# A change to a kernel

A Trainium2 kernel in raw Bass. Each change is traced through the code before it is run; then its result is given, and at the end why.

## The inputs

From the reference program:

~~~python
D_MODEL = 2048
BATCH = 1
SEQ = 256
DEPTH = 1
DEC_BATCH = 8
DEC_SEQ = 8
PAST_LEN = 2048
PAGE_SIZE = 128
HEAD_DIM = 128
CONV_WIDTH = (D_MODEL * 3) // 8
POOL_WIDTH = D_MODEL // 4
CHUNK_WIDTH = D_MODEL - CONV_WIDTH - POOL_WIDTH
CONV_K = 3
CHUNK = 128
N_CHUNK_HEADS = CHUNK_WIDTH // HEAD_DIM
POOL_WINDOWS = (2, 4, 8, 16)
N_POOL_GROUPS = len(POOL_WINDOWS)
POOL_GROUP_DIM = POOL_WIDTH // N_POOL_GROUPS
POOL_BUF = max(POOL_WINDOWS) - 1
IN_WIDTH = 3 * CONV_WIDTH + 2 * CHUNK_WIDTH + POOL_WIDTH
N_EXPERT_GROUPS = 4
EXPERTS_PER_GROUP = 4
N_EXPERTS = N_EXPERT_GROUPS * EXPERTS_PER_GROUP
TOP_K_EXPERT = 2
D_EXPERT = D_MODEL // 4
ALPHA = (2 * DEPTH) ** 0.25
BETA = (8 * DEPTH) ** -0.25
LN_EPS = 1e-5
kernel_name = "hybrid_conv_chunkmlp_pool_hmoe_step"
_drawn_inputs = setup_inputs
def setup_inputs(seed: int = 0) -> dict:
    key = jax.random.key(seed)
    ks = jax.random.split(key, 26)
    f = jnp.float32
    nrm = lambda k, s: jax.random.normal(k, s, f)
    return {
        "x_prompt": nrm(ks[0], (BATCH, SEQ, D_MODEL)),
        "x_sample": nrm(ks[1], (DEC_BATCH, DEC_SEQ, D_MODEL)),
        "state_conv": nrm(ks[2], (DEPTH, DEC_BATCH, CONV_K - 1, CONV_WIDTH)),
        "state_pool": nrm(ks[3], (DEPTH, DEC_BATCH, POOL_BUF, POOL_WIDTH)),
        "w_in": nrm(ks[4], (DEPTH, D_MODEL, IN_WIDTH)) * D_MODEL ** -0.5,
        "conv_w": nrm(ks[5], (DEPTH, CONV_K, CONV_WIDTH)) * CONV_K ** -0.5,
        "sgu_ln_g": 1.0 + 0.1 * nrm(ks[6], (DEPTH, CHUNK_WIDTH)),
        "sgu_ln_b": 0.01 * nrm(ks[7], (DEPTH, CHUNK_WIDTH)),
        "sgu_w": nrm(ks[8], (DEPTH, N_CHUNK_HEADS, CHUNK, CHUNK)) * CHUNK ** -0.5,
        "sgu_b": 1.0 + 0.1 * nrm(ks[9], (DEPTH, N_CHUNK_HEADS, CHUNK)),
        "pool_w": nrm(ks[10], (DEPTH, N_POOL_GROUPS, POOL_GROUP_DIM, POOL_GROUP_DIM)) * POOL_GROUP_DIM ** -0.5,
        "pool_scale": 1.0 + 0.1 * nrm(ks[11], (DEPTH, POOL_WIDTH)),
        "w_out": nrm(ks[12], (DEPTH, D_MODEL, D_MODEL)) * (D_MODEL ** -0.5 * BETA),
        "ln1_g": 1.0 + 0.1 * nrm(ks[13], (DEPTH, D_MODEL)),
        "ln1_b": 0.01 * nrm(ks[14], (DEPTH, D_MODEL)),
        "router_group_w": nrm(ks[15], (DEPTH, D_MODEL, N_EXPERT_GROUPS)) * D_MODEL ** -0.5,
        "router_group_b": 0.01 * nrm(ks[16], (DEPTH, N_EXPERT_GROUPS)),
        "router_expert_w": nrm(ks[17], (DEPTH, D_MODEL, N_EXPERTS)) * D_MODEL ** -0.5,
        "router_expert_b": 0.01 * nrm(ks[18], (DEPTH, N_EXPERTS)),
        "expert_w_gate": nrm(ks[19], (DEPTH, N_EXPERTS, D_MODEL, D_EXPERT)) * D_MODEL ** -0.5,
        "expert_w_up": nrm(ks[20], (DEPTH, N_EXPERTS, D_MODEL, D_EXPERT)) * D_MODEL ** -0.5,
        "expert_w_down": nrm(ks[21], (DEPTH, N_EXPERTS, D_EXPERT, D_MODEL)) * (D_EXPERT ** -0.5 * BETA),
        "ln2_g": 1.0 + 0.1 * nrm(ks[22], (DEPTH, D_MODEL)),
        "ln2_b": 0.01 * nrm(ks[23], (DEPTH, D_MODEL)),
    }
def setup_inputs(seed=0):
    import zlib
    import numpy as np
    out = dict(_drawn_inputs(seed))
    spreads = {}
    factors = {'sgu_ln_b': 5.804,
     'ln1_b': 3.563,
     'router_group_b': 8.0,
     'router_expert_b': 14.886,
     'ln2_b': 5.779}
    for name, (base, spread) in spreads.items():
        noise = np.random.default_rng([zlib.crc32(name.encode()), seed]).standard_normal(out[name].shape)
        drawn = base * np.exp(spread * noise) if base else spread * noise
        out[name] = __import__('jax').numpy.asarray(drawn.astype(out[name].dtype))
    for name, factor in factors.items():
        out[name] = (out[name] * factor).astype(out[name].dtype)
    return out
~~~

## The kernel

This version passes the check below. Parts that the changes do not touch are left out, as marked.

~~~python
import concourse.bass as bass
from concourse import mybir
FP32 = mybir.dt.float32
F32R = mybir.dt.float32r
INT32 = mybir.dt.int32
ALU = mybir.AluOpType
ACT = mybir.ActivationFunctionType
AXX = mybir.AxisListType.X
P = 128
ALPHA = 2 ** 0.25
EPS = 1e-5
class Tally:
    def __init__(self, sem):
        self.sem, self.value, self.base, self.per = sem, 0, 0, None
    def inc(self, instruction):
        instruction.then_inc(self.sem, 1)
        self.value = self.value + 1
        self.base += 1
        return self.value
    def enter(self, turn, per):
        self.start, self.per = self.base, per
        self.value = self.base + turn * per
    def leave(self, turns):
        assert self.base - self.start == self.per, (self.base - self.start, self.per)
        self.base = self.value = self.start + self.per * turns
def hybrid_trunk_kernel(nc, x_prompt, x_sample, state_conv, state_pool, w_in, conv_w, sgu_ln_g,
# ... lines 27 to 30 left out
    D = x_prompt.shape[2]
    SEQ = x_prompt.shape[1]
    NB, NT = x_sample.shape[0:2]
    NTOK = SEQ + NB * NT
    TILES = [(0, P), (P, P), (SEQ, NTOK - SEQ)]
    KT = D // P
    CONV = state_conv.shape[3]
    POOL = state_pool.shape[3]
    CHW = D - CONV - POOL
    CT, HT, PT = CONV // P, CHW // P, POOL // P
    PBUF = state_pool.shape[2]
    NG, NE = rg_w.shape[2], re_w.shape[2]
    EG = NE // NG
    F = w_gate.shape[3]
    FT = F // P
    GW = 2 * P
    CK = 8
    CH = CK * GW
    RING = 3
    G_P, G_V, G_U, G_H, G_C, G_B, G_O = 0, 2, 5, 8, 11, 14, 17
    G_END = G_O + D // GW
# ... lines 52 to 57 left out
    USE = {name: n for n, name in enumerate(uses)}
    USE_O = len(uses)
    C = 64
    HD = D // 2
    HK = KT // 2
    FH = F // 2
    PAIRS = 4
    UNITS = PAIRS + FT // 2
    SLOTS = 9
    FIRST = 11
    EARLY = 5
    RP = 32
    RQ = P // RP
    NR = NG + NE
    BIG = 512.0
    KB = 1024
    base = (nc.sbuf_base + 63) // 64 * 64
    def at(name, offset, shape, dt=FP32):
        return nc.alloc_sbuf_tensor_at(name, shape, dt, offset=base + offset, align_bytes=4)
    RAW0 = 0
    X_ALL = RAW0 + 48 * KB
    TOK0 = X_ALL + 32 * KB
    T0 = TOK0 + 24 * KB
    XA = T0 + 24 * KB
    XT_B = KT * NTOK * 4
    YT_HI0, YT_LO0 = XA + 2 * XT_B, XA + 3 * XT_B
    MISC = XA + 4 * XT_B + 6 * KB
# ... lines 85 to 87 left out
    gu_w = [at(f"gu_w{s}", slot_at[s], [P, 2, CH]) for s in range(FIRST)]
    down_w = [at(f"down_w{s}", slot_at[s], [P, 2, D]) for s in range(FIRST)]
    aln_g = at("aln_g", RAW0 + 16 * KB, [P, D])
    aln_b = at("aln_b", RAW0 + 24 * KB, [P, D])
# ... lines 92 to 99 left out
    ROW = NTOK * 4
    ZW = 2 + SEQ + NB * (2 + NT)
    PW = PBUF + SEQ + NB * (PBUF + NT)
# ... lines 103 to 130 left out
    LATE = XA + 24 * KB
# ... lines 132 to 140 left out
    CO = MISC + PT * ROW
    ident = at("ident", CO, [P, P])
    before = at("before", CO + 512, [P, P], F32R)
# ... lines 144 to 154 left out
    NAT = X_ALL + XT_B
# ... lines 156 to 165 left out
    G0 = YT_HI0
    xT = at("xT", G0, [P, PAIRS, 4, C])
    y_hi = at("y_hi", G0 + 8 * KB, [P, HD], F32R)
    group_slot = at("group_slot", G0 + 12 * KB, [P, 3, P], F32R)
    gated = at("gated", G0 + 13 * KB + 512, [P, EG, 2, C])
    placeT = at("placeT", G0 + 15 * KB + 512, [P, EG, P], F32R)
    y_lo = at("y_lo", G0 + 17 * KB + 512, [P, HD], F32R)
    aT = at("aT", MISC, [P, FT // 2, 2, C])
    a_sb = at("a_sb", G0 + 4 * KB, [C, F])
    order = at("order", MISC + KB, [P, EG, P])
# ... lines 176 to 178 left out
    member = at("member", CO + 2640, [P, 3, NR], F32R)
    last_aT = at("last_aT", G0 + 13 * KB + 512, [P, FT // 2, 2, C])
    last_hi = at("last_hi", G0, [P, HD], F32R)
    last_lo = at("last_lo", G0 + 8 * KB, [P, HD], F32R)
    all_silu = at("all_silu", MISC - 16 * KB, [P, F])
    all_act = at("all_act", MISC - 14 * KB, [P, F])
    all_actT = at("all_actT", MISC - 12 * KB, [P, FT, P])
    small = [MISC + 576]
    def little(name, shape, dt=FP32):
        n = 4
        for d in shape[1:]:
            n *= d
        t = at(name, small[0], shape, dt)
        small[0] += n
        assert small[0] <= CO
        return t
    LG = NG + 1
    FACTS = 3 + 2 * EG
# ... lines 197 to 209 left out
    rest = little("rest", [P, 3, NE])
    ahead = little("ahead", [P, 3, NE])
    small[0] = max(small[0], MISC + 3 * KB)
    facts = little("facts", [P, 3, NG, FACTS])
    group_rank = little("group_rank", [P, 3, NG])
    token_i = little("token_i", [P, 3], INT32)
    token = little("token", [P, 3])
    number = little("number", [P, 4], F32R)
    gbT = little("gbT", [P, 2, 2, HK])
    norm_bias = little("norm_bias", [P, 3])
    count_max = little("count_max", [P, 1])
    fullest = little("fullest", [P, 2], INT32)
    row = [little(f"row{g}", [P, 1], INT32) for g in range(NG)]
    sample_row = [little(f"sample_row{g}", [P, 1], INT32) for g in range(NG)]
    in_prompt = little("in_prompt", [P, 1])
    zstats = little("zstats", [P, 4, 6])
    zmv = little("zmv", [P, 2])
    zrstd = little("zrstd", [P, 1])
    spare = little("spare", [P, 1])
    row_no = little("row_no", [P, 1])
    fits = little("fits", [P, 1])
    one_of = little("one_of", [16, 16], F32R)
    ps = nc.alloc_psum_tensor("ps", [P, 8, 512], FP32)
    S = nc.alloc_semaphore
    act_step = S("act_step")
    raw_full = [S(f"raw_full{s}") for s in range(3)]
    unit_full = [S(f"unit_full{s}") for s in range(FIRST)]
    ring_used = S("ring_used")
    hi_ready, lo_ready = S("hi_ready"), S("lo_ready")
    first_half = S("first_half")
    w_used = S("w_used")
    x_in = [S(f"x_in{i}") for i in range(3)]
    pool_const = S("pool_const")
    par_in = S("par_in")
    sgu_in = S("sgu_in")
    bias_in = S("bias_in")
    state_in = S("state_in")
    tb_full = [S(f"tb_full{b}") for b in range(2)]
    tb_free = [S(f"tb_free{b}") for b in range(2)]
    x_full, xhi_ready, xlo_ready = S("x_full"), S("xhi_ready"), S("xlo_ready")
    pair_free = [S(f"pair_free{k}") for k in range(3)]
    dve_step = S("dve_step")
    yhi_ready, ylo_ready = S("yhi_ready"), S("ylo_ready")
    diff_ready, z_ready = S("diff_ready"), S("z_ready")
    var_ready, std_ready, vn_ready = S("var_ready"), S("std_ready"), S("vn_ready")
    gb_in = S("gb_in")
    small_out = S("small_out")
    copy_out = S("copy_out")
    sp_turns = S("sp_turns")
    rw_in = S("rw_in")
    gb_nat_in = S("gb_nat_in")
    rw_ready, sums_ready, both_made = S("rw_ready"), S("sums_ready"), S("both_made")
    norm_ready = S("norm_ready")
    x_whole, zt_ready, zt_used = S("x_whole"), S("zt_ready"), S("zt_used")
    rows_made, rows_read, rows_seen, first_column = S("rows_made"), S("rows_read"), S("rows_seen"), S("first_column")
# ... lines 265 to 273 left out
    order_ready, gated_ready = S("order_ready"), S("gated_ready")
    first_made, group0_ready, told_ready = S("first_made"), S("group0_ready"), S("told_ready")
    gatedT_full, gatedT_ready = S("gatedT_full"), S("gatedT_ready")
    xT_full, xT_ready = S("xT_full"), S("xT_ready")
# ... lines 278 to 293 left out
    z_dram = nc.dram_tensor("z_rows", (NTOK, D), FP32).ap()
    def tb(n):
        return n % 2, n // 2 + 1
    def wait_read(eng, *names):
        for name in names:
            b, full = tb(USE[name])
            eng.wait_ge(tb_free[b], full)
    def wait_group_read(eng, g):
        eng.wait_ge(pair_free[g % 3], g // 3 + 1)
    win_v = w_in[0].rearrange("(t p) n -> p t n", p=P)
    wout_v = w_out[0].rearrange("(j p) n -> p j n", p=P)
    COL_P, COL_V = 3 * CONV + 2 * CHW, 3 * CONV + CHW
    x_tiles = [x_prompt[0, 0:P, :], x_prompt[0, P:SEQ, :], x_sample.rearrange("b t d -> (b t) d")]
    HALF_O = (1, 0)
    ROWB, LGB = 6, 7
    def wait_alone(eng, sem, value, turns):
        eng.wait_ge(sem, value)
        eng.sem_inc(turns, 1)
    def small_inputs(sp):
        sp.dma_start(par_nat[0:3 * CT, :], conv_w[0].rearrange("k (j p) -> (k j) p", p=P))\
           .then_inc(par_in, 16)
        sp.dma_start(par_nat[3 * CT:3 * CT + PT, :], pool_scale[0].rearrange("(j p) -> j p", p=P))\
           .then_inc(par_in, 16)
        sp.dma_start(poolw[:, :, :], pool_w[0].rearrange("g c d -> c g d")).then_inc(par_in, 16)
        sp.dma_start(sconv_nat[:, :], state_conv[0].rearrange("b r c -> (b r) c")).then_inc(state_in, 16)
        sp.dma_start(spool_nat[:, :], state_pool[0].rearrange("b r c -> (b r) c")).then_inc(state_in, 16)
        sp.dma_start(ws_nat[:, :, :], sgu_w[0].rearrange("h t s -> t h s")).then_inc(sgu_in, 16)
        sp.wait_ge(pool_const, 5)
        for b in range(NB):
            sp.dma_start(wsb_nat[NT * b:NT * (b + 1), :, NT * b:NT * (b + 1)],
                          sgu_w[0][:, 0:NT, 0:NT].rearrange("h t s -> t h s")).then_inc(sgu_in, 16)
        sp.dma_start(sg_g[:, :], sgu_ln_g[0:1, :].to_broadcast([P, CHW])).then_inc(gb_in, 16)
        sp.dma_start(sg_b[:, :], sgu_ln_b[0:1, :].to_broadcast([P, CHW])).then_inc(gb_in, 16)
        sp.dma_start(new_pool_sample[0][:, 0:PBUF - NT, :], state_pool[0][:, NT:PBUF, :])\
           .then_inc(copy_out, 16)
    gate_v = w_gate[0].rearrange("e (h p c) f -> p e h c f", h=2, c=HK)
    up_v = w_up[0].rearrange("e (h p c) f -> p e h c f", h=2, c=HK)
    down_v = w_down[0].rearrange("e (s p j) d -> p e s j d", s=2, j=2)
    ORDER = [(0, u) for u in range(PAIRS)]
    for e in range(1, NE):
        ORDER += [(e, u) for u in range(PAIRS)] + [(e - 1, u) for u in range(PAIRS, UNITS)]
    ORDER += [(NE - 1, u) for u in range(PAIRS, UNITS)]
    AT = {unit: i for i, unit in enumerate(ORDER)}
    DMAS = [2 if u < PAIRS and (e == 0 or (e, u) == (1, 0)) else 1 for e, u in ORDER]
    def slot(i):
        return i if i < FIRST else (i - FIRST) % SLOTS
    def all_in(i):
        return 16 * sum(DMAS[n] for n in range(i + 1) if slot(n) == slot(i))
    def units_used(i):
        return i - FIRST + 1 if i < FIRST + SLOTS else i - SLOTS + 1
    def load_half(sp, i, n):
        e, u = ORDER[i]
        s, h, c = slot(i), u // 2, 4 * (u % 2)
        src = (gate_v, up_v)[n]
        if e:
            src, c = gate_v, 4 * n
        sp.dma_start(gu_w[s][:, n, :].rearrange("p (c f) -> p c f", c=4), src[:, e, h, c:c + 4, :])\
          .then_inc(unit_full[s], 16)
    def sp_program(sp):
        def load_x(i):
            m = TILES[i][1]
            sp.dma_start(tok[0:m, i, :], x_tiles[i]).then_inc(x_in[i], 16)
        load_x(0)
        load_x(1)
        load_x(2)
        for c in range(2 * G_O):
            if c == 3:
                small_inputs(sp)
            if c >= RING:
                sp.wait_ge(w_used, c - RING + 1)
            g, h = c // 2, c % 2
            col = COL_P + GW * g if g < G_V else COL_V - CONV * ((g - G_V) // 3) + GW * ((g - G_V) % 3)
            sp.dma_start(raw[c % 3][:, :].rearrange("p (t n) -> p t n", t=CK),
                         win_v[:, CK * h:CK * h + CK, col:col + GW]).then_inc(raw_full[c % 3], 16)
# ... lines 368 to 409 left out
    def group_products(pe, g, acts, halves, turn=0, turns_at=0, wait_half=None, between=None,
# ... lines 411 to 413 left out
        if free:
            pe.wait_ge(*free)
        elif g >= 3:
            pe.wait_ge(pair_free[pair], g // 3 + turn * (turns_at // 3))
        for n in range(2):
            if n and wait_half:
                pe.wait_ge(*wait_half)
            k = (2 * g + n) % 3
            pe.wait_ge(lo_ready, 2 * g + n + 1 + turn * (2 * turns_at))
            wh = w_hi[k][:, :].rearrange("p (t n) -> p t n", t=CK)
            wl = w_lo[k][:, :].rearrange("p (t n) -> p t n", t=CK)
            if n and by_column:
                for f in range(2):
                    out, col = ps[:, 2 * pair + f, 0:NTOK], slice(P * f, P * (f + 1))
                    for t in range(CK):
# ... lines 429 to 431 left out
                        last = pe.matmul(out, wl[:, t, col], hi[:, kt, :], start=False, stop=(t == CK - 1))
                    last.then_inc(w_used if f else first_column, 1)
                continue
            for t in range(CK):
                kt = CK * halves[n] + t
                for f in range(2):
                    out = ps[:, 2 * pair + f, 0:NTOK]
                    col = slice(P * f, P * (f + 1))
                    pe.matmul(out, wh[:, t, col], hi[:, kt, :], start=(n == 0 and t == 0), stop=False)
                    pe.matmul(out, wh[:, t, col], lo[:, kt, :], start=False, stop=False)
                    last = pe.matmul(out, wl[:, t, col], hi[:, kt, :], start=False,
                                     stop=(n == 1 and t == CK - 1))
                if t == CK - 1:
                    last.then_inc(w_used, 1)
                if between:
                    between(CK * n + t)
    def first_products(pe):
        hi, lo = xT_hi, xT_lo
        pe.wait_ge(xlo_ready, 12)
        for n in range(2):
            wh = w_hi[n][:, :].rearrange("p (t n) -> p t n", t=CK)
            wl = w_lo[n][:, :].rearrange("p (t n) -> p t n", t=CK)
            if n == 0:
                pe.wait_ge(first_half, 1)
            else:
                pe.wait_ge(hi_ready, n + 1)
            for t in range(CK):
                if n == 0 and t == CK // 2:
                    pe.wait_ge(hi_ready, 1)
                kt = CK * n + t
                for f in range(2):
                    out, col = ps[:, f, 0:NTOK], slice(P * f, P * (f + 1))
                    pe.matmul(out, wh[:, t, col], hi[:, kt, :], start=(n == 0 and t == 0), stop=False)
                    pe.matmul(out, wh[:, t, col], lo[:, kt, :], start=False, stop=False)
            pe.wait_ge(lo_ready, n + 1)
            for t in range(CK):
                kt = CK * n + t
                for f in range(2):
                    out, col = ps[:, f, 0:NTOK], slice(P * f, P * (f + 1))
                    last = pe.matmul(out, wl[:, t, col], hi[:, kt, :], start=False,
                                     stop=(n == 1 and t == CK - 1))
            last.then_inc(w_used, 1)
    def pe_mixer(pe):
        def bank_of(n, add=0):
            b, full = tb(n)
            if n >= 2:
                pe.wait_ge(tb_free[b], full - 1 + add)
            return b, ps[:, TB0 + b, :]
# ... lines 480 to 491 left out
        X, Y = (xT_hi, xT_lo), (yT_hi, yT_lo)
# ... lines 493 to 546 left out
        def mix_head(h):
            b, bank = bank_of(USE[f"mix{h}"])
            head = slice(P * h, P * (h + 1))
            for c in range(2):
                pe.matmul(bank[:, P * c:P * (c + 1)], vtok[:, c, head], wsT[:, h, :], start=True, stop=True)
            pe.matmul(bank[:, SEQ:NTOK], vtok[0:64, 2, head], wsbT[:, h, :], start=True, stop=True)\
              .then_inc(tb_full[b], 1)
        def heads_between(k):
            if k == 0:
                pe.wait_ge(vn_ready, 3)
            if k % 2 == 0 and k // 2 < HT:
                mix_head(k // 2)
        group_products(pe, 7, X, (0, 1), between=heads_between)
# ... lines 560 to 569 left out
        def route(tiles):
            for kt in tiles:
                j = kt % RQ
                last = pe.matmul(ps[RP * j:RP * (j + 1), LGB, 0:NTOK], rw[:, kt, :], zt[kt // 2 % 3][:, kt % 2, :],
                                 start=(kt < RQ), stop=(kt >= KT - RQ))
            return last
        def rows_of(k, columns):
            for f in columns:
                pe.wait_ge(zt_ready, k + 1 + (f if k == 7 else 0))
                if f == 0:
                    if k == 0:
# ... lines 581 to 619 left out
    def split_hi(act, c, turn=0, per=0):
        k = c % 3
        act.wait_ge(raw_full[k], 16 * (c // 3 + 1) + turn * (16 * per // 3))
        if c >= RING:
            act.wait_ge(w_used, c - RING + 1 + turn * per)
        act.activation(w_hi[k][:, :], raw[k][:, :], ACT.Copy).then_inc(hi_ready, 1)
    def split_lo(dve, c, turn=0, per=0):
        k = c % 3
        if c == 0:
            dve.wait_ge(first_half, 1)
        dve.wait_ge(hi_ready, c + 1 + turn * per)
        dve.tensor_tensor(w_lo[k][:, :], raw[k][:, :], w_hi[k][:, :].bitcast(FP32), ALU.subtract)\
           .then_inc(lo_ready, 1)
    def copy_rows(act, k):
        act.wait_ge(rows_made, k + 1)
        if k == 1:
            act.wait_ge(sums_ready, 2)
        if k >= 2:
            act.wait_ge(z_stored[k % 2], 32 * (k // 2))
            act.wait_ge(rows_seen, k - 1)
        part = z_part[k % 2]
        act.activation(part[:, 0:2, :], ps[:, ROWB, :].rearrange("p (i c) -> p i c", i=2), ACT.Copy).then_inc(rows_read, 1)
        for f in range(2):
            act.activation(part[0:64, 2, P * f:P * (f + 1)], ps[64 * f:64 * (f + 1), 2 * ((G_O + k) % 3), NTOK:NTOK + P],
                           ACT.Copy).then_inc(rows_read, 1)
    def store_rows(act, k):
        act.wait_ge(rows_read, 3 * (k + 1))
        col, part = slice(GW * k, GW * (k + 1)), z_part[k % 2]
        act.dma_start(z_dram[0:SEQ, col].rearrange("(i p) c -> p i c", p=P), part[:, 0:2, :]).then_inc(z_stored[k % 2], 16)
        act.dma_start(z_dram[SEQ:NTOK, col], part[0:64, 2, :]).then_inc(z_stored[k % 2], 16)
    def act_mixer(act):
        def copy_use(name, out, in_of):
            b, full = tb(USE[name])
            act.wait_ge(tb_full[b], full)
            act.activation(out, in_of(ps[:, TB0 + b, :]), ACT.Copy).then_inc(tb_free[b], 1)
        def copy_group(g, out):
            pair = g % 3
            act.wait_ge(w_used, 2 * g + 2)
            act.activation(out, ps[:, 2 * pair:2 * pair + 2, 0:NTOK], ACT.Copy)\
               .then_inc(pair_free[pair], 1)
        def y_hi(first, n):
            act.activation(yT_hi[:, first:first + n, :], tmp[:, 0:n, :], ACT.Copy).then_inc(yhi_ready, 1)
# ... lines 662 to 671 left out
        def sample_new(g2, width, hist):
            return g2.rearrange("p j (b t) -> p j b t", b=NB)[:, :, :, hist:hist + NT]
        for g in range(G_O + 1):
            if g > 0:
                split_hi(act, 2 * g)
            if g == 2:
                copy_use("par", parT[:, :], lambda bank: bank[:, 0:3 * CT + PT])
                for j in range(PT):
# ... lines 680 to 682 left out
                    act.activation(out[:, :, 0:PBUF],
                                   ps[:, TB0 + b, P * j:P * j + NB * PBUF].rearrange("p (b t) -> p b t", b=NB),
                                   ACT.Copy).then_inc(tb_free[b] if j == PT - 1 else act_step, 1)
                copy_use("sconv", zstate[:, :, :],
                         lambda bank: bank[:, 0:CT * 2 * NB].rearrange("p (j c) -> p j c", j=CT))
# ... lines 688 to 691 left out
            if g in (1, 2):
# ... lines 693 to 701 left out
                for f in range(2):
                    out = pext[:, 2 * k + f, PBUF + SEQ:PW].rearrange("p (b t) -> p b t", b=NB)
                    last = act.activation(out[:, :, PBUF:PBUF + NT],
                                          ps[:, 2 * k + f, SEQ:NTOK].rearrange("p (b t) -> p b t", b=NB),
                                          ACT.Copy)
                    last.then_inc(pair_free[k] if f else act_step, 1)
            if g == 3:
                wait_read(act, f"pool{PT - 2}", f"pool{PT - 1}")
# ... lines 710 to 771 left out
    def dve_mixer(dve):
        steps = Tally(dve_step)
        def link(instruction):
            dve.wait_ge(dve_step, steps.inc(instruction))
        def y_lo(first, n, count):
            dve.wait_ge(yhi_ready, count)
            dve.tensor_tensor(yT_lo[:, first:first + n, :], tmp[:, 0:n, :],
                              yT_hi[:, first:first + n, :].bitcast(FP32), ALU.subtract)\
               .then_inc(ylo_ready, 1)
            dve.wait_ge(ylo_ready, count)
        def norm_scale():
            dve.tensor_scalar(vstd[:, :], vmv[:, :, 1], EPS, None, ALU.add).then_inc(var_ready, 1)
# ... lines 784 to 796 left out
        def samples(t, j, hist):
            return t[:, j, hist + SEQ:].rearrange("p (b t) -> p b t", b=NB)
        def new(t):
            return t[:, SEQ:NTOK].rearrange("p (b t) -> p b t", b=NB)
        for g in range(G_O + 1):
# ... lines 802 to 814 left out
            if g == 2:
# ... lines 816 to 819 left out
                for n, dst in enumerate((sum_a, sum_b, sum_a, sum_b)):
# ... lines 821 to 837 left out
                    if n < PT - 1:
                        link(last)
                    else:
                        last.then_inc(diff_ready, 1)
                    src = dst
# ... lines 843 to 932 left out
        def router_weights():
# ... lines 934 to 938 left out
            for k, to in enumerate((rw, rwb)):
                part = gb_nat[:, k, :].unsqueeze(2)
                for col, n, w in ((0, NG, rg_nat), (NG, NE, re_nat)):
                    last = dve.tensor_tensor(to[:, :, col:col + n], w[:, :, :], part.to_broadcast([P, KT, n]), ALU.mult)
                    if k == 0:
                        last.then_inc(rw_ready, 1)
                    else:
                        steps.inc(last)
            dve.wait_ge(dve_step, steps.value)
# ... lines 948 to 955 left out
        def make_zt(k, columns=slice(0, 2)):
            pair = (G_O + k) % 3
            if k == 0:
                dve.wait_ge(x_whole, 4)
                dve.wait_ge(w_used, 2 * G_O)
            if k >= 3:
                dve.wait_ge(zt_used, (k - 3) // 2 + 1)
            a, b = columns.start, columns.stop
            last = dve.scalar_tensor_tensor(out=zt[k % 3][:, columns, :], in0=x_all[:, 2 * k + a:2 * k + b, :],
                                            scalar=ALPHA, in1=ps[:, 2 * pair + a:2 * pair + b, 0:NTOK],
                                            op0=ALU.mult, op1=ALU.add)
            last.then_inc(zt_ready, 1)
        def row_sums(k):
            part = z_part[k % 2]
            dve.wait_ge(rows_read, 3 * k + 1)
            for i in range(2):
                steps.inc(dve.bn_stats(xstats[:, i, k, :], part[:, i, :]))
            dve.wait_ge(rows_read, 3 * k + 3)
            dve.bn_stats(xstats[0:64, 2, k, :], part[0:64, 2, :]).then_inc(rows_seen, 1)
        for k in range(8):
# ... lines 976 to 980 left out
            if k < 7:
                dve.wait_ge(w_used, c)
                make_zt(k)
            else:
                dve.wait_ge(both_made, 1)
                link(dve.tensor_copy(both[:, :, :].rearrange("p k n -> p (k n)"), ps[:, 3, 0:2 * NR]))
# ... lines 987 to 1000 left out
        dve.wait_ge(std_ready, 2)
        link(dve.reciprocal(vrstd[:, :], vrstd[:, :]))
        dve.scalar_tensor_tensor(out=norm_bias[:, :], in0=vmv[:, :, 0], scalar=-1.0, in1=vrstd[:, :],
                                 op0=ALU.mult, op1=ALU.mult).then_inc(norm_ready, 1)
        dve.wait_ge(norm_ready, 1)
        return steps, link
    y_tiles = [y_prompt[0, 0:P, :], y_prompt[0, P:SEQ, :], y_sample.rearrange("b t d -> (b t) d")]
    ACC, Y, GU, MS, COUNTS, INFO = 0, 4, 6, 7, 4, 5
    FILLS = 4
    Z_BANKS = (0, 1, 2, 3, 6, 7)
    SPREAD = {(3, 0): 0, (3, 1): 1, (3, 2): 2, (4, 0): 3, (4, 2): 4, (5, 0): 5, (5, 1): 6, (5, 2): 7}
    def where(e):
        return e // EG, e % EG
    def fill_bank(e, j):
        return j if e == 0 else MS
    def sp_experts(sp):
        for i in range(EARLY, len(ORDER)):
            e, u = ORDER[i]
            s = slot(i)
            if i == EARLY:
                sp.wait_ge(w_used, CHUNKS1 - 2)
            elif i == EARLY + 1:
                sp.wait_ge(zt_ready, 7)
            elif i == EARLY + 2:
                sp.wait_ge(w_used, CHUNKS1 - 1)
            elif i == EARLY + 3:
                sp.wait_ge(w_used, CHUNKS1)
            elif i == EARLY + 4:
                sp.wait_ge(group0_ready, 1)
            if i >= FIRST:
                sp.wait_ge(ring_used, units_used(i))
            if u < PAIRS:
                sp.dma_start(gu_w[s][:, :, :].rearrange("p g c -> p (g c)"),
                             (gate_v, up_v)[u % 2][:, e, u // 2, :, :].rearrange("p c f -> p (c f)"))\
                  .then_inc(unit_full[s], 16)
            else:
                sp.dma_start(down_w[s][:, :, :].rearrange("p j d -> p (j d)"),
                             down_v[:, e, u - PAIRS, :, :].rearrange("p j d -> p (j d)"))\
                  .then_inc(unit_full[s], 16)
    def sp_finish(sp):
        sp.wait_ge(out_done, 32 * NG)
        sp.wait_ge(copy_out, 16)
        sp.wait_ge(small_out, 16 * (4 + NB))
    def pool_experts(pool):
        pool.wait_ge(ylo_ready, 7)
        for k, src in enumerate((ln1_g, ln1_b)):
            pool.dma_start(gbT[:, k, :, :], src[0].rearrange("(h p c) -> p h c", h=2, c=HK))\
                .then_inc(gbT_in, 16)
        pool.iota(token_i[:, :], [[P, 3]], base=-int(BIG), channel_multiplier=1).then_inc(pool_const, 1)
        pool.affine_select(out=earlier[:, :, :], in_=ones[:, 0:16].bitcast(FP32).rearrange("p (j i) -> p j i", j=4),
                           compare_op=ALU.is_gt, fill=0.0, base=0, pattern=[[1, 4], [-1, 4]],
                           channel_multiplier=0).then_inc(pool_const, 1)
        pool.wait_ge(pool_const, 13)
        pool.tensor_copy(token[:, :], token_i[:, :]).then_inc(pool_const, 1)
        pool.memset(lgT[:, NTOK:3 * P], 0.0).then_inc(lgT_pad, 1)
        pool.wait_ge(z_stored[0], 32 * 4)
        pool.wait_ge(z_stored[1], 32 * 4)
        def gather(g):
            pool.wait_ge(xg_zero, g % 2 + 1)
            pool.wait_ge(rows_ready, g + 1)
            pool.indirect_dma_start(
                out=xg[g % 2][:, :], out_offset=None, in_=z_dram,
                in_offset=bass.IndirectOffsetOnAxis(ap=row[g][:, 0:1], axis=0),
                bounds_check=NTOK - 1, oob_is_err=False).then_inc(gathered, 16)
        def scatter(g):
            pool.wait_ge(z_normed, g + 1)
            pool.indirect_dma_start(
                out=y_prompt[0], out_offset=bass.IndirectOffsetOnAxis(ap=row[g][:, 0:1], axis=0),
                in_=xg[g % 2][:, :], in_offset=None,
                bounds_check=SEQ - 1, oob_is_err=False).then_inc(out_done, 16)
            pool.indirect_dma_start(
                out=y_tiles[2], out_offset=bass.IndirectOffsetOnAxis(ap=sample_row[g][:, 0:1], axis=0),
                in_=xg[g % 2][:, :], in_offset=None,
                bounds_check=NTOK - SEQ - 1, oob_is_err=False).then_inc(out_done, 16)
        gather(0)
        gather(1)
        pool.wait_ge(ring_used, FIRST)
        for n, src in enumerate((ln1_g, ln1_b, ln2_g, ln2_b)):
            pool.dma_start(ln_nat[4 * n:4 * n + 4, :], src[0].rearrange("(q c) -> q c", q=4)).then_inc(ln_nat_in, 16)
# ... lines 1080 to 1084 left out
    def keep_busy(pe, n):
        for _ in range(n):
            pe.matmul(ps[:, 2, :], before[:, :], ones[:, :].unsqueeze(1).to_broadcast([P, 4, P]), start=True, stop=True)
# ... lines 1088 to 1095 left out
        def places_of(bank, cols, done):
            out = ps[:, bank, 0:3 * NR].rearrange("p (i n) -> p i n", i=3)[:, :, cols]
            pe.matmul(out, before[:, :], member[:, :, cols], start=True, stop=False)
            pe.matmul(out[:, 1:3, :], ones[:, :], member[:, 0:2, cols], start=False, stop=False)
            pe.matmul(out[:, 2:3, :], ones[:, :], member[:, 0:1, cols], start=False, stop=True).then_inc(done, 1)
# ... lines 1101 to 1117 left out
    def pe_experts(pe):
        def info(g, n, done):
            for i, (t0, m) in enumerate(TILES):
                last = pe.matmul(ps[:, INFO, 0:n], group_slot[0:m, i, :].bitcast(FP32), facts[0:m, i, g, 0:n],
                                 start=(i == 0), stop=(i == 2))
            last.then_inc(done, 1)
        def fill(e, j):
# ... lines 1125 to 1131 left out
            for c in range(4):
                col = HD * (j // 2) + 4 * (j % 2) + c
                last = pe.transpose(ps[:, fill_bank(e, j), P * c:P * (c + 1)],
                                    xg[g % 2][:, col:HD * (j // 2 + 1):HK], order[:, k, :])
            last.then_inc(xT_full, 1)
        def spread(e, j):
            n = SPREAD[e, j]
            pe.wait_ge(y_ready, e - 1)
            pe.wait_ge(ln_spread, n) if n else pe.wait_ge(ln_lo_ready, 1)
            if (e, j) == (4, 2):
                pe.wait_ge(told_ready, 3)
            for q in range(2):
                r = 2 * n + q
                one = one_of[:, r:r + 1].to_broadcast([16, P])
                pe.matmul(ps[:, Y + q, :], one, ln_hi[:, :], start=True, stop=False)
                last = pe.matmul(ps[:, Y + q, :], one, ln_lo[:, :], start=False, stop=True)
            last.then_inc(ln_made, 1)
        def weights_back(g):
            pe.wait_ge(gated_ready, g + 1)
            pe.wait_ge(xT_ready, FILLS * (EG * g + 3))
            for k in range(EG):
                last = pe.transpose(ps[:, MS, P * k:P * (k + 1)],
                                    gated[:, k, :, :].rearrange("p h s -> p (h s)"), ident[:, :])
            last.then_inc(gatedT_full, 1)
        def combine(e):
            g, k = where(e)
            pe.wait_ge(y_ready, e + 1)
            parts = (last_hi, last_lo) if e == NE - 1 else (y_hi, y_lo)
            if k == 0:
                pe.wait_ge(gatedT_ready, g + 1)
                if g:
                    pe.wait_ge(acc_read, g)
            for q in range(2):
                if e == NE - 1 and q:
                    pe.wait_ge(y_ready, NE + 1)
                for n, y in enumerate(parts):
                    for h in range(2):
                        half = slice(C * h, C * (h + 1))
                        last = pe.matmul(ps[:, ACC + 2 * h + q, :], placeT[half, k, :],
                                         y[half, 512 * q:512 * (q + 1)], start=(k == 0 and n == 0),
                                         stop=(k == EG - 1 and n == 1))
                if e == NE - 1 and q == 0:
                    last.then_inc(acc_half, 1)
            if k == EG - 1:
                last.then_inc(acc_full, 1)
        def last_rows(b):
            pe.wait_ge(rows_scaled, 1)
            pe.matmul(ps[:, ACC + b, :], ident[:, :], xg[(NG - 1) % 2][:, 512 * b:512 * (b + 1)],
                      start=False, stop=False)
        def gate_up(e, j):
            pe.wait_ge(xT_ready, FILLS * e + j + 1)
            if e and j == 0:
                pe.wait_ge(a_ready, e)
            if e == 0:
                i = AT[e, j]
                pe.wait_ge(unit_full[slot(i)], all_in(i))
                sides = [gu_w[slot(i)][:, side, :].rearrange("p (c f) -> p c f", c=4) for side in range(2)]
                used = 1
            else:
                at_half = [AT[e, j // 2 * 2 + side] for side in range(2)]
                if j % 2 == 0:
                    for i in at_half:
                        pe.wait_ge(unit_full[slot(i)], all_in(i))
                sides = [gu_w[slot(i)][:, j % 2, :].rearrange("p (c f) -> p c f", c=4) for i in at_half]
                used = 2 * (j % 2)
            for c in range(4):
                x = xT[:, j, c, :]
                for side in range(2):
                    last = pe.matmul(ps[C * side:C * (side + 1), GU, :], x, sides[side][:, c, :],
                                     start=(j == 0 and c == 0), stop=(j == PAIRS - 1 and c == 3))
            if used:
                last.then_inc(ring_used, used)
        def turn_a(e):
            pe.wait_ge(a_ready, e + 1)
            bank = Y
            if e == NE - 1:
                bank = MS
                pe.wait_ge(xT_ready, FILLS * NE)
                pe.wait_ge(gatedT_ready, NG)
            elif e:
                pe.wait_ge(y_ready, e)
            if e + 1 in (3, 4, 5):
                pe.wait_ge(ln_spread, (3, 5, 8)[e - 2])
            for c in range(FT // 2):
                for h in range(2):
                    last = pe.transpose(ps[:, bank, P * c + C * h:P * c + C * (h + 1)],
                                        a_sb[:, FH * h + c:FH * (h + 1):2], ident[0:C, 0:C])
            last.then_inc(aT_full, 1)
        def down(e, between=None):
            pe.wait_ge(aT_ready, e + 1)
            pe.wait_ge(told_ready, min((e + 1) // EG + 2, NG))
            turned, out = (aT, Y) if e < NE - 1 else (last_aT, GU)
            for u in range(2):
                if u and between:
                    between()
                i = AT[e, PAIRS + u]
                pe.wait_ge(unit_full[slot(i)], all_in(i))
                for q in range(2):
                    for n in range(2):
                        f = 2 * u + n
                        for side in range(2):
                            col = HD * side + 512 * q
                            last = pe.matmul(ps[C * side:C * (side + 1), out + q, :], turned[:, f % 2, f // 2, :],
                                             down_w[slot(i)][:, n, col:col + 512],
                                             start=(f == 0), stop=(f == FT - 1))
                    if e == NE - 1 and u and q == 0:
                        last.then_inc(half_down, 1)
                last.then_inc(ring_used, 1)
        pe.wait_ge(group0_ready, 1)
        pe.wait_ge(rows_ready, 1)
        info(0, FACTS, info_made)
        keep_busy(pe, 16)
        fill(0, 0)
        fill(0, 1)
        keep_busy(pe, 3)
        for e in range(NE):
            g, k = where(e)
            for j in range(PAIRS):
                gate_up(e, j)
                if (e, j) == (0, 0):
                    fill(0, 2)
                    fill(0, 3)
                if e == NE - 1:
                    last_rows(j)
                if e + 1 < NE:
                    fill(e + 1, j)
                if k == 0 and j == 1 and g < NG - 1:
                    pe.wait_ge(group_slot_ready, g + 2)
                    pe.wait_ge(told_ready, g + 1)
                    if e:
                        pe.wait_ge(y_ready, e - 1)
                    if e == 4:
                        pe.wait_ge(ln_spread, 4)
# ... lines 1265 to 1267 left out
            if e == 0:
                pe.wait_ge(facts_ready, 1)
                continue
            turn_a(e - 1)
            if e > 1:
# ... lines 1273 to 1280 left out
    def zeros(act, n):
        act.activation(xg[n][:, :].rearrange("p (a b) -> p a b", b=P),
                       slots[:, :].unsqueeze(1).to_broadcast([P, D // P, P]), ACT.Copy, scale=0.0).then_inc(xg_zero, 1)
# ... lines 1284 to 1297 left out
    def act_experts(act):
        def evict_fill(e, j):
            n = FILLS * e + j + 1
            act.wait_ge(xT_full, n)
            for c in range(4):
                hc = 4 * (j % 2) + c
                last = act.activation(xT[:, j, c, :], ps[:, fill_bank(e, j), P * c:P * c + C],
                                      ACT.Identity, bias=gbT[:, 1, j // 2, hc:hc + 1],
                                      scale=gbT[:, 0, j // 2, hc:hc + 1])
            last.then_inc(xT_ready, 1)
        def turned_a(e):
            to, bank = (aT, Y) if e < NE - 1 else (last_aT, MS)
            act.wait_ge(aT_full, e + 1)
            act.copy(to[:, :, :, :].rearrange("p c h s -> p (c h s)"), ps[:, bank, 0:FH]).then_inc(aT_ready, 1)
        def high(to, src, g, k):
            act.activation(to, src, ACT.Copy, scale=gate_of_slot[:, g, k:k + 1]).then_inc(y_hi_ready, 1)
        def results(e):
            g, k = where(e)
            if e < NE - 1:
                turned_a(e)
            if e % EG == 0 and e:
                root(e // EG - 1)
            if e == NE - 2:
                turned_a(NE - 1)
            if e == NE - 1:
                act.wait_ge(half_down, 1)
                high(last_hi[:, 0:512], ps[:, GU, :], g, k)
            act.wait_ge(ring_used, AT[e, UNITS - 1] + 1)
            if e == NE - 1:
                high(last_hi[:, 512:HD], ps[:, MS, :], g, k)
            else:
                act.wait_ge(gatedT_ready, g + 1)
                high(y_hi[:, :].rearrange("p (b c) -> p b c", b=2), ps[:, Y:Y + 2, :], g, k)
        def root(g):
            act.wait_ge(z_var, g + 1)
            act.activation(zrstd[:, :], zrstd[:, :], ACT.Sqrt).then_inc(z_std, 1)
        def copy_spread(e, j):
            n = SPREAD[e, j]
            to, col = (aln_g, aln_b, lng, lnb)[n // 2], 1024 * (n % 2)
            act.wait_ge(ln_made, n + 1)
            act.activation(to[:, col:col + 1024].rearrange("p (b c) -> p b c", b=2), ps[:, Y:Y + 2, :], ACT.Copy,
                           scale=ALPHA if n < 4 else 1.0).then_inc(ln_spread, 1)
        act.activation(one_of[:, :], ident[0:16, 0:16], ACT.Copy).then_inc(one_of_ready, 1)
        act.wait_ge(gbT_in, 32)
        for j in range(FILLS):
            evict_fill(0, j)
        for e in range(NE):
            g, k = where(e)
            if e + 1 < NE:
                for j in range(FILLS - 1):
                    evict_fill(e + 1, j)
                    if (e, j) in SPREAD:
                        copy_spread(e, j)
            act.wait_ge(ring_used, AT[e, PAIRS - 1] + 1)
            if e:
                act.wait_ge(aT_full, e)
# ... lines 1354 to 1358 left out
            if e == 2:
                act.wait_ge(ln_nat_in, 16 * 4)
                act.activation(ln_hi[:, :], ln_nat[:, :], ACT.Copy).then_inc(ln_hi_ready, 1)
            if k == 1 and g:
                act.activation(spare[:, :], vstd[:, 0:1], ACT.Silu)
        results(NE - 1)
        act.activation(spare[:, :], vstd[:, 0:1], ACT.Sqrt)
        root(NG - 1)
    def dve_router(dve, steps, link):
        def tt(out, a, b, op):
            link(dve.tensor_tensor(out, a, b, op))
        def rows(g):
            dve.tensor_scalar(row[g][:, :], ps[:, INFO, 0:1], BIG, None, ALU.add).then_inc(rows_ready, 1)
            link(dve.tensor_scalar(in_prompt[:, :], ps[:, INFO, 0:1], SEQ - BIG, BIG, ALU.is_lt, ALU.mult))
            steps.inc(dve.scalar_tensor_tensor(out=sample_row[g][:, :], in0=ps[:, INFO, 0:1], scalar=BIG - SEQ,
                                               in1=in_prompt[:, :], op0=ALU.add, op1=ALU.add))
        ROWS = [P, 3, NR]
# ... lines 1376 to 1383 left out
        GROUPS = [P, 3, NG]
# ... lines 1385 to 1408 left out
        SH = [P, 3 * LG, 4, 4]
# ... lines 1410 to 1416 left out
        def by(t):
            return t.rearrange("p i (g j) -> p i g j", g=NG)
# ... lines 1419 to 1448 left out
        link(dve.tensor_scalar(facts[:, :, :, 1:1 + EG], by(ahead[:, :, :]), fits[:, 0:1], None, ALU.mult))
        dve.tensor_scalar(row_no[:, :], token[:, 0:1], BIG + 1.0, None, ALU.add).then_inc(group0_ready, 1)
        return rows
    def dve_experts(dve, steps, link, rows):
        def places(g):
            dve.tensor_tensor(group_slot[:, :, :], slots[:, :].unsqueeze(1).to_broadcast([P, 3, P]),
                              group_rank[:, :, g:g + 1].to_broadcast([P, 3, P]), ALU.is_equal)\
               .then_inc(group_slot_ready, 1)
        def learn(g):
            dve.wait_ge(info_made, g + 1)
            dve.tensor_copy(told[:, g, :], ps[:, INFO, 0:FACTS]).then_inc(told_ready, 1)
# ... lines 1460 to 1474 left out
        def turned_places(g):
            dve.wait_ge(gatedT_full, g + 1)
            steps.inc(dve.tensor_reduce(gate_of_slot[:, g, :], ps[:, MS, :].rearrange("p (k s) -> p k s", k=EG), AXX,
                                        ALU.add))
            dve.wait_ge(dve_step, steps.value)
            dve.tensor_scalar(placeT[:, :, :].rearrange("p k s -> p (k s)"), ps[:, MS, :], 0.0, None,
                              ALU.not_equal).then_inc(gatedT_ready, 1)
        def low(e, to, src, high):
            g, k = where(e)
            dve.scalar_tensor_tensor(out=to, in0=src, scalar=gate_of_slot[:, g, k:k + 1], in1=high.bitcast(FP32),
                                     op0=ALU.mult, op1=ALU.subtract).then_inc(y_ready, 1)
        def normalise(g):
            x = xg[g % 2]
            dve.wait_ge(gathered, 16 * g + 16)
            for h in range(2):
                half = slice(HD * h, HD * (h + 1))
                dve.tensor_scalar(x[:, half], x[:, half], told[:, g, 1 + 2 * EG:2 + 2 * EG],
                                  told[:, g, 2 + 2 * EG:3 + 2 * EG], ALU.mult, ALU.add).then_inc(xn_ready, 1)
        def residual_rows(g):
            x = xg[g % 2]
            if g == 0:
                dve.wait_ge(ln_spread, 4)
            dve.wait_ge(xT_full, FILLS * EG * (g + 1))
            link(dve.tensor_tensor(x[:, :], x[:, :], aln_g[:, :], ALU.mult))
            if g < NG - 1:
                link(dve.tensor_tensor(x[:, :], x[:, :], aln_b[:, :], ALU.add))
            else:
                dve.tensor_tensor(x[:, :], x[:, :], aln_b[:, :], ALU.add).then_inc(rows_scaled, 1)
# ... lines 1503 to 1578 left out
    GLOADS = 2 * PAIRS + FT
    WSLOT = (2, 3, 4, 5, 6, 7)
    def overflow(eng, general, first=None):
        eng.wait_ge(facts_ready, 1)
        most = eng.value_load(fullest[0:1, 0:1], min_val=0, max_val=NTOK)
        if first:
            first(eng)
        with eng.If(most > C):
            general(eng)
# ... lines 1588 to 1665 left out
        def link(instruction):
            dve.wait_ge(all_step, steps.inc(instruction))
# ... lines 1668 to 1704 left out
        def _(sp):
            sp_program(sp)
            sp_experts(sp)
            overflow(sp, sp_general, sp_finish)
        @block.gpsimd
        def _(pool):
            pool_program(pool)
            pool_experts(pool)
        @block.scalar
        def _(act):
            act_mixer(act)
            act_router(act)
            act_experts(act)
            overflow(act, act_general)
        @block.tensor
        def _(pe):
            pe_mixer(pe)
            pe_router(pe)
            pe_experts(pe)
            overflow(pe, pe_general)
        @block.vector
        def _(dve):
            steps, link = dve_mixer(dve)
            rows = dve_router(dve, steps, link)
            dve_experts(dve, steps, link, rows)
            overflow(dve, dve_general)
_INS = ["x_prompt", "x_sample", "state_conv", "state_pool", "w_in", "conv_w", "sgu_ln_g", "sgu_ln_b",
# ... lines 1732 to 1734 left out
def kernel(**inputs):
# ... lines 1736 to 1741 left out
    for name in _INS:
        a = np.ascontiguousarray(inputs[name])
        arrays[f"in_{name}"] = a
        args.append(nc.dram_tensor(f"in_{name}", a.shape, mb.dt.from_np(a.dtype),
# ... lines 1746 to 1753 left out
    for i, shape in enumerate(outs):
        args.append(nc.dram_tensor(f"out_{i}", shape, mb.dt.float32, kind="ExternalOutput").ap())
# ... lines 1756 to 1759 left out
~~~

## The check

Each version is built for the chip and then run in the instruction-level simulator with its race detector on. The run must end, and the outputs must be finite and agree with the reference within bounds. A version can fail by a data race, a semaphore race, a deadlock, NaN or inf, wrong values, a read of memory that it has not written, or a refusal by the build. The simulator fills memory that was never written with NaN and refuses most reads of bytes that still belong to an earlier tile. The race detector takes semaphore waits and drains, with what follows from them, as order. Queue order serves between TensorE's matmuls and transposes, except in the row-tile case below; on another engine it does not order a compute instruction's write after an earlier compute instruction's read, whatever the distance. It also counts as data races, when nothing orders them, two engines on one PSUM bank and 32-partition quadrant, reads included; two matmuls from different row tiles of one tiling mode into one bank and quadrant; and two Pool instructions in which different Q7 cores both read or both write the same 16 partitions, the cores being counted from each operand's start partition. A wait on an engine's compute instruction covers its earlier compute instructions. Most reads of SBUF or PSUM bytes last written under another tensor's name are refused, padding included.

## Change 1, to the kernel above

~~~diff
--- before.py
+++ after.py
@@ -234,7 +234,7 @@
     act_step = S("act_step")
     raw_full = [S(f"raw_full{s}") for s in range(3)]
     unit_full = [S(f"unit_full{s}") for s in range(FIRST)]
-    ring_used = S("ring_used")
+    ring_used, last_in = S("ring_used"), S("last_in")
     hi_ready, lo_ready = S("hi_ready"), S("lo_ready")
     first_half = S("first_half")
     w_used = S("w_used")
@@ -334,7 +334,9 @@
         ORDER += [(e, u) for u in range(PAIRS)] + [(e - 1, u) for u in range(PAIRS, UNITS)]
     ORDER += [(NE - 1, u) for u in range(PAIRS, UNITS)]
     AT = {unit: i for i, unit in enumerate(ORDER)}
-    DMAS = [2 if u < PAIRS and (e == 0 or (e, u) == (1, 0)) else 1 for e, u in ORDER]
+    SPLIT = EARLY + 4
+    LAST = len(ORDER) - 1
+    DMAS = [2 if i == SPLIT or u < PAIRS and (e == 0 or (e, u) == (1, 0)) else 1 for i, (e, u) in enumerate(ORDER)]
     def slot(i):
         return i if i < FIRST else (i - FIRST) % SLOTS
     def all_in(i):
@@ -1025,10 +1027,15 @@
                 sp.wait_ge(w_used, CHUNKS1 - 1)
             elif i == EARLY + 3:
                 sp.wait_ge(w_used, CHUNKS1)
-            elif i == EARLY + 4:
-                sp.wait_ge(group0_ready, 1)
             if i >= FIRST:
                 sp.wait_ge(ring_used, units_used(i))
+            if i in (SPLIT, LAST):
+                for n in range(2):
+                    if i == SPLIT and n:
+                        sp.wait_ge(group0_ready, 1)
+                    sp.dma_start(down_w[s][:, n, :], down_v[:, e, u - PAIRS, n, :])\
+                      .then_inc(last_in if i == LAST and n else unit_full[s], 16)
+                continue
             if u < PAIRS:
                 sp.dma_start(gu_w[s][:, :, :].rearrange("p g c -> p (g c)"),
                              (gate_v, up_v)[u % 2][:, e, u // 2, :, :].rearrange("p c f -> p (c f)"))\
@@ -1226,15 +1233,17 @@
                     between()
                 i = AT[e, PAIRS + u]
                 pe.wait_ge(unit_full[slot(i)], all_in(i))
-                for q in range(2):
-                    for n in range(2):
-                        f = 2 * u + n
-                        for side in range(2):
-                            col = HD * side + 512 * q
-                            last = pe.matmul(ps[C * side:C * (side + 1), out + q, :], turned[:, f % 2, f // 2, :],
-                                             down_w[slot(i)][:, n, col:col + 512],
-                                             start=(f == 0), stop=(f == FT - 1))
-                    if e == NE - 1 and u and q == 0:
+                for k in range(4):
+                    n, q = (k // 2, k % 2) if i == LAST else (k % 2, k // 2)
+                    f = 2 * u + n
+                    if i == LAST and k == 2:
+                        pe.wait_ge(last_in, 16)
+                    for side in range(2):
+                        col = HD * side + 512 * q
+                        last = pe.matmul(ps[C * side:C * (side + 1), out + q, :], turned[:, f % 2, f // 2, :],
+                                         down_w[slot(i)][:, n, col:col + 512],
+                                         start=(f == 0), stop=(f == FT - 1))
+                    if i == LAST and n and q == 0:
                         last.then_inc(half_down, 1)
                 last.then_inc(ring_used, 1)
         pe.wait_ge(group0_ready, 1)
~~~

### Trace

1. Hunks in order.
- Semaphores: adds `last_in` beside `ring_used`.
- `ORDER` tables: adds `SPLIT = EARLY + 4` and `LAST = len(ORDER) - 1`; `DMAS` gives 2 at `i == SPLIT`. Touches `all_in` for that unit's slot.
- `sp_experts`: drops the wait on `group0_ready` ahead of all of unit `EARLY + 4`. Units SPLIT and LAST are loaded as two DMAs into `down_w[s][:, n, :]`. SPLIT's second half waits for `group0_ready`; LAST's second half increments `last_in`.
- `down`: the q/n loops become one k loop. LAST runs n outermost, waits for `last_in` at k = 2 and increments `half_down` at n = 1, q = 0. Touches banks GU, MS, Y and Y+1.

2. Numbers. F = 512, so FT = 4, UNITS = 4 + 2 = 6, NE = 16. ORDER holds (0,0..3) at 0..3, (1,0..3) at 4..7, (0,4) at 8, (0,5) at 9, (2,0..3) at 10..13, (1,4) at 14, (1,5) at 15, and so on to 96 entries. SPLIT = 9 is (0,5); LAST = 95 is (15,5). Both are down units, so `u - PAIRS` = 1 in both and `down_v[:, e, 1, n, :]` is in range. Neither takes a gate/up index.

3. Slots and counts. `slot(9)` = 9, since 9 < FIRST = 11. Later units take `(i - 11) % 9`, hence 0..8, so slot 9 is filled once. `all_in(9)` = 16·2 = 32, and the two DMAs each give 16 to `unit_full[9]`. Could 32 be met with one half missing? Each DMA contributes at most 16, and the full sum needs both; this closes on `.then_inc(last_in if i == LAST and n else unit_full[s], 16)`. The Trainium skill page on DMA warns that two DMAs sharing a semaphore make intermediate values meaningless; here the wait is on the full total.

4. Slot 3. `slot(95)` = 84 % 9 = 3. Its units are 3 (DMAS 2), then 14, 23, 32, ..., 86, 95 (DMAS 1 each). Unit 95 contributes 16 to `unit_full[3]` through its n = 0 half only, matching DMAS[95] = 1. The other half raises `last_in` to 16, its only printed increment. The precedence in `2 if i == SPLIT or u < PAIRS and (...)` leaves all other entries as before. Counts agree.

5. Overwriting slot 3. Before either half of unit 95, SP executes `sp.wait_ge(ring_used, units_used(i))`, with units_used(95) = 95 − 9 + 1 = 87. The previous unit in the slot is 86, the 87th in ORDER. PE increments `ring_used` in ORDER, including the pair increment of 2 at odd j. The wait therefore covers PE's reads of both halves; the second DMA follows the same wait on the same issuing sequencer. Closed.

6. Shapes. `down_v` has order p e s j d; fixing e, s and j leaves [128, 2048]. `down_w[s][:, n, :]` is [128, 2048], 8 KiB per partition. Partition is dim 0 on the SBUF side, the last dim is contiguous, and dtype handling is that of the unsplit load. SP is a legal issuer for plain copies.

7. PE reads, ordinary trip (e = 0, u = 0, i = 8). k = 0..3 gives (n,q) = (0,0),(1,0),(0,1),(1,1), identical to the old nest. f = 0 starts each bank, with f = 1 next. For i = 9, f is 2 then 3, stopping at f = 3. Both halves of slot 9 are covered by the wait for 32. Local k does not disturb the enclosing g, k, because `down` assigns its own.

8. PE reads, last trip (i = 95, u = 1). k = 0: n 0, q 0, bank GU = 6; k = 1: n 0, q 1, bank 7; then wait for `last_in`; k = 2: n 1, q 0; k = 3: n 1, q 1. Only n = 0 data is read before the wait. `start` is false throughout, so u = 0's partial sums in both banks are added to; f = 2 and f = 3 each occur once per bank and side. The interleave crosses two banks, and the Trainium skill's PSUM page makes the clear of `first_mm` per bank and quadrant, so neither group loses its bits.

9. Is `half_down` early? It sits on side 1 of k = 2, the final matmul into bank 6. ScalarE then runs `high(last_hi[:, 0:512], ps[:, GU, :], g, k)`, while PE's remaining k = 3 writes bank 7. The banks differ, and matmuls complete in program order, so the increment covers both sides. Bank 7 is read only after `ring_used` reaches 96, set on the last matmul of k = 3. `half_down` and `ring_used` are on different instructions. `turned_a(15)` reads MS before `aT_ready`, which `down` awaits. Closed.

10. Deadlock? SP stops for `group0_ready` at SPLIT's second half, the same place in its queue as before, with only one half issued earlier. DVE gives `group0_ready` at the end of the router, which by printed lines needs no expert weight. PE itself waits for `group0_ready` before any expert work. For `last_in`, SP issues both LAST halves back to back after 87 units are used. No cycle.

11. The early half of slot 9. Unit 9's n = 0 half now goes after only unit 8's `sp.wait_ge(w_used, CHUNKS1)`. What lies at `slot_at[9]` in its first 8 KiB? The `slot_at` lines and several router tensors' addresses are left out. At `w_used` = CHUNKS1, readers of raw, w_hi and w_lo are done: PE waited for `lo_ready`, which follows DVE's read of raw and w_hi. Router tensors after that point, such as z_part, the last zt and the last pair of `x_all`, are not covered by that wait. If one lies in the first half, this is a race. The printed layout gives a hint only: `aln_g` and `aln_b` fill RAW0 + 16 KiB to + 32 KiB, exactly one slot's span, suggesting a slot not refilled there, inside the raw and w_hi area. The placement cannot be settled; the retained wait on n = 1 is consistent with router data only in the second half, but does not prove it.

12. Unit 10 (slot 10) is issued after the n = 1 wait in SP's order, so it is still behind `group0_ready`. The dropped wait leaves no other unit uncovered.

13. The general path: `unit_full[9]` ends at 32 instead of 16. WSLOT is (2..7), not 9, and `unit_full[3]` would end 16 below `all_in(95)` only if LAST's DMAS were counted as 2, which it is not. The bodies of sp_general and pe_general are left out. An average of 40 tokens per expert against C = 64 makes the branch unlikely.

14. Weighing. Counts, shapes, PSUM order, slot reuse and `half_down` all close. The riskiest new access is SPLIT's first-half DMA, ordered only by `sp.wait_ge(w_used, CHUNKS1)`; the line that closes the reads of raw and w_hi is that wait, with an unseen placement as the residual risk of a data race. The forecast is a pass.

Verdict before the run: it passes the check (chance of passing: 70 in 100).

### Result

The version passed the check. It also gave the right result on a Trainium2 chip.

## Why change 1 passed

A near version failed with a semaphore race:

~~~text
SemaphoreRace: PE (I-5631) waits for semaphore $107 unit_full3 >= 192, which can be met by SP (I-529) (incremented it to 192) and also by SP (I-530) (incremented it to 208): on hardware the wait may pass after either.
~~~

From that version to this one:

~~~diff
--- before.py
+++ after.py
@@ -235,5 +235,5 @@
     raw_full = [S(f"raw_full{s}") for s in range(3)]
     unit_full = [S(f"unit_full{s}") for s in range(FIRST)]
-    ring_used = S("ring_used")
+    ring_used, last_in = S("ring_used"), S("last_in")
     hi_ready, lo_ready = S("hi_ready"), S("lo_ready")
     first_half = S("first_half")
@@ -337,5 +337,5 @@
     SPLIT = EARLY + 4
     LAST = len(ORDER) - 1
-    DMAS = [2 if i in (SPLIT, LAST) or u < PAIRS and (e == 0 or (e, u) == (1, 0)) else 1 for i, (e, u) in enumerate(ORDER)]
+    DMAS = [2 if i == SPLIT or u < PAIRS and (e == 0 or (e, u) == (1, 0)) else 1 for i, (e, u) in enumerate(ORDER)]
     def slot(i):
         return i if i < FIRST else (i - FIRST) % SLOTS
@@ -1034,5 +1034,6 @@
                     if i == SPLIT and n:
                         sp.wait_ge(group0_ready, 1)
-                    sp.dma_start(down_w[s][:, n, :], down_v[:, e, u - PAIRS, n, :]).then_inc(unit_full[s], 16)
+                    sp.dma_start(down_w[s][:, n, :], down_v[:, e, u - PAIRS, n, :])\
+                      .then_inc(last_in if i == LAST and n else unit_full[s], 16)
                 continue
             if u < PAIRS:
@@ -1232,11 +1233,10 @@
                     between()
                 i = AT[e, PAIRS + u]
-                if i < LAST:
-                    pe.wait_ge(unit_full[slot(i)], all_in(i))
+                pe.wait_ge(unit_full[slot(i)], all_in(i))
                 for k in range(4):
                     n, q = (k // 2, k % 2) if i == LAST else (k % 2, k // 2)
                     f = 2 * u + n
-                    if i == LAST and q == 0:
-                        pe.wait_ge(unit_full[slot(i)], all_in(i) - 16 * (1 - n))
+                    if i == LAST and k == 2:
+                        pe.wait_ge(last_in, 16)
                     for side in range(2):
                         col = HD * side + 512 * q
~~~

The place most easily broken is the last down unit, index 95 in slot 3, which PE now begins using when only half of it has landed. The near version put both halves on `unit_full[3]` and had PE wait for `all_in(i) - 16 * (1 - n)`. Recounted: unit 3 gives 32, units 14 to 86 give nine times 16, so 176. The first half takes the semaphore to 192 and the second to 208. PE waited for 192, which 16 from either DMA could supply; the message names these two increments, SP I-529 and I-530.

This version sends the second half to its own semaphore through `.then_inc(last_in if i == LAST and n else unit_full[s], 16)`. `DMAS` counts unit 95 once, so `all_in(95)` is 192, the final total of the expert loads on that semaphore, and `pe.wait_ge(last_in, 16)` precedes the reads of n = 1.

The rule comes from the message, and the Trainium skill's DMA page agrees: two in-flight DMAs sharing a semaphore can fill each other's count, and only the full total shows that all data landed. SPLIT may share `unit_full[9]` because its wait is for the whole 32.

The trace in hindsight. Steps 4 and 8 decided it: one increment of 16 for each of unit 95's two semaphores, and no n = 1 read before `last_in`. Step 3 cited the very rule that the near version broke. Steps 11 and 14 say that SPLIT's first half is ordered "only" by the wait for `CHUNKS1`, but SP had also passed `sp.wait_ge(zt_ready, 7)` ahead of unit 6.

Step 11 rested on left-out lines (`slot_at`, the router tensors' places, `CHUNKS1`) and on a hint from `aln_g` and `aln_b`. The simulator pass settles its doubt for the detector: no unordered access was found there. The chip run gave the right result. Step 13's estimate of 40 per expert recounts (320 tokens times 2 over 16), but that the general branch is unlikely is a guess; the left-out general bodies matter only if it is taken. Step 10 leaned on router lines partly left out.

To carry over. When one load is split into two DMAs so that a consumer can start on the first half, check that each partial wait has its own semaphore; a shared semaphore serves only a wait for the full total of both, unless the second DMA's increment is ordered after the partial wait or after the increments that the wait counts.
